# A change to a kernel

A Trainium2 kernel in raw Bass. Each change is traced through the code before it is run; then its result is given, and at the end why.

## The inputs

From the reference program:

~~~python
D_MODEL = 1024
BATCH = 1
SEQ = 1024
DEPTH = 2
CHUNK = 64
N_EVEN = (DEPTH + 1) // 2
N_ODD = DEPTH // 2
RMS_EPS = 1e-6
RWKV_WIDTH = D_MODEL // 2
RWKV_HEAD_DIM = 64
RWKV_HEADS = RWKV_WIDTH // RWKV_HEAD_DIM
RWKV_DECAY_RANK = 64
RWKV_A_RANK = 64
RWKV_GATE_RANK = 128
RWKV_COLS = 3 * RWKV_WIDTH + RWKV_DECAY_RANK + RWKV_A_RANK + RWKV_GATE_RANK
RWKV_GN_EPS = 64e-5
LRU_WIDTH = D_MODEL // 2
LRU_BLOCKS = 8
LRU_BLOCK_DIM = LRU_WIDTH // LRU_BLOCKS
CONV_WIDTH = 4
LRU_C = 8.0
LRU_COLS = 2 * LRU_WIDTH
AB_COLS = RWKV_COLS + LRU_COLS
AB_MIX_WIDTH = RWKV_WIDTH + LRU_WIDTH
HGRN_WIDTH = D_MODEL
HGRN_EXPAND = 128
HGRN_HEADS = HGRN_WIDTH // HGRN_EXPAND
HGRN_COLS = 4 * HGRN_WIDTH
N_GROUPS = 4
EXPERTS_PER_GROUP = 8
N_EXPERTS = N_GROUPS * EXPERTS_PER_GROUP
TOP_K = 2
EXPERT_FF = 512
ROUTE_BLOCK = 128
kernel_name = "hybrid_rwkv7_rglru_hgrn2_hmoe"
~~~

The reference program's inputs, by name, type and shape:

~~~text
x: float32 [1, 1024, 1024]
norm_mix: float32 [2, 1024]
norm_ffn: float32 [2, 1024]
norm_final: float32 [1024]
ab_w_in: float32 [1, 1024, 2816]
rw_mu: float32 [1, 1792]
rw_w0: float32 [1, 512]
rw_w2: float32 [1, 64, 512]
rw_a0: float32 [1, 512]
rw_a2: float32 [1, 64, 512]
rw_g2: float32 [1, 128, 512]
rw_k_k: float32 [1, 512]
rw_k_a: float32 [1, 512]
rw_r_k: float32 [1, 8, 64]
rw_ln_w: float32 [1, 512]
rw_ln_b: float32 [1, 512]
lru_conv_w: float32 [1, 4, 512]
lru_conv_b: float32 [1, 512]
lru_w_a: float32 [1, 8, 64, 64]
lru_b_a: float32 [1, 512]
lru_w_x: float32 [1, 8, 64, 64]
lru_b_x: float32 [1, 512]
lru_lambda: float32 [1, 512]
ab_w_out: float32 [1, 1024, 1024]
c_w_in: float32 [1, 1024, 4096]
c_lower_bound: float32 [2, 1024]
c_norm_w: float32 [1, 1024]
c_w_out: float32 [1, 1024, 1024]
moe_w_group: float32 [2, 1024, 4]
moe_b_group: float32 [2, 4]
moe_w_expert: float32 [2, 1024, 32]
moe_b_expert: float32 [2, 32]
moe_w_gate: float32 [2, 32, 1024, 512]
moe_w_up: float32 [2, 32, 1024, 512]
moe_w_down: float32 [2, 32, 512, 1024]
~~~

## The kernel

This version passes the check below. Parts that the changes do not touch are left out, as marked.

~~~python
from contextlib import ExitStack, contextmanager
import concourse.bass as bass
from concourse import mybir
F32 = mybir.dt.float32
F32R = mybir.dt.float32r
I32 = mybir.dt.int32
U32 = mybir.dt.uint32
ALU = mybir.AluOpType
ACT = mybir.ActivationFunctionType
AX = mybir.AxisListType
P = 128
D = 1024
S = 1024
KT = D // P
TT = S // P
HALF = 512
NH = S // HALF
EPS = 1e-6
W_RW = D // 2
NPAIR = W_RW // P
HD = 64
GN_EPS = 64e-5
AB_COLS = 3 * W_RW + 64 + 64 + 128 + D
AB_TILES = AB_COLS // P
T_R, T_GATE, T_K, T_V, T_WA, T_G, T_XB = 0, 4, 8, 12, 16, 17, 18
RW_TILES = AB_TILES - 8
NCH = S // HD
# ... lines 28 to 34 left out
def take(eng, sem, n=1):
    eng.wait_ge(sem, n)
    eng.sem_inc(sem, -n)
class Chain:
    def __init__(self, eng, sem):
        self.eng, self.sem, self.n = eng, sem, 0
    def __call__(self, ins):
        self.n += 1
        ins.then_inc(self.sem, 1)
        self.eng.wait_ge(self.sem, self.n)
@contextmanager
def phase(nc, c):
    with ExitStack() as ctx:
        sems, tag = [], nc.next_id()
        def sem(name, by_pool_dma=False):
            if by_pool_dma:
                return c.ctx.enter_context(nc.semaphore(f"{name}_{tag}"))
            s = ctx.enter_context(nc.semaphore(name))
            sems.append(s)
            return s
        def sb(name, shape, dt=F32):
            return ctx.enter_context(nc.sbuf_tensor(f"{name}_{tag}", shape, dt))
        yield sem, sb
        with nc.Block() as block:
            @block.gpsimd
            def _(pool):
                for s in sems:
                    pool.sem_clear(s)
def bcast(ap, axis, n):
    ap = ap.unsqueeze(axis)
    shape = list(ap.shape)
    shape[axis] = n
    return ap.to_broadcast(shape)
# ... lines 68 to 70 left out
def mix_in(nc, c, a, proj, h_T, h_low, b):
# ... lines 72 to 74 left out
    ab, bb = b.ab, b.bb
# ... lines 76 to 78 left out
    SLOT = [T_XB, T_XB + 1, T_WA, T_GATE, T_GATE + 1, T_XB + 2, T_XB + 3, T_GATE + 2, T_GATE + 3,
# ... lines 80 to 87 left out
    with phase(nc, c) as (sem, sb):
        x_in = [sem(f"x_in{t}") for t in range(TT)]
        made, gain_in, squared, var_ready, std_ready, hn_ready, turned, h_high_done, h_low_done, order = (
# ... lines 91 to 122 left out
        ps = c.ps
        flat = lambda ap: ap.rearrange("p h n -> p (h n)")
        chunked = lambda ap: ap.rearrange("p (n q) -> p n q", q=HD)
        bank = lambda i: 2 * (i % 2)
        b_za = lambda j: 4
        with nc.Block() as block:
            @block.sync
            def _(sp):
# ... lines 131 to 161 left out
            def _(pool):
# ... lines 163 to 179 left out
                for p in (0, HD):
# ... lines 181 to 183 left out
                    low = c.lower_1[p:p + HD, :].rearrange("p (n h) -> p n h", h=2)
                    keep(low, [[-2, 32], [-1000, 2]], -1, 1)
                    keep(low, [[2, 32], [0, 2]], 1, -1)
                    for i, w in enumerate(LEVELS):
                        up = c.upper[p:p + HD, i, :].rearrange("p (n h q) -> p n h q", h=2, q=w)
# ... lines 189 to 194 left out
            def _(pe):
                def turn(t):
# ... lines 197 to 203 left out
                def project(i, h):
# ... lines 205 to 210 left out
                    tok = slice(h * HALF, (h + 1) * HALF)
# ... lines 212 to 228 left out
                def decay_rate(j):
# ... lines 230 to 235 left out
                    for h in range(NH):
                        tok = slice(h * HALF, (h + 1) * HALF)
# ... lines 238 to 281 left out
            def _(act):
# ... lines 283 to 288 left out
                def high(t):
                    act.wait_ge(turned, t + 1)
                    bk = 4 + 2 * (t % 2)
# ... lines 292 to 297 left out
                def evac(i):
                    act.wait_ge(summed, i + 1)
                    into, src = proj[:, SLOT[i], :], flat(ps[:, bank(i):bank(i) + 2, :])
# ... lines 301 to 342 left out
                def wa_ready():
                    act.wait_ge(mixed, 1)
                    act.activation(proj[0:HD, T_WA, :], proj[0:HD, T_WA, :], ACT.Tanh).then_inc(wa_tanh, 1)
                def decay_rate(j):
                    act.wait_ge(za_summed, j + 1)
                    act.activation(ab[:, j, :], flat(ps[:, 4:6, :]), ACT.Sigmoid, bias=w0[:, j:j + 1]).then_inc(z_done, 1)
                    act.activation(bb[:, j, :], flat(ps[:, 6:8, :]), ACT.Sigmoid, bias=a0[:, j:j + 1]).then_inc(a_done, 1)
# ... lines 350 to 355 left out
                def key_factor(j):
                    act.wait_ge(kk_summed, j + 1)
                    act.wait_ge(a_done, j + 1)
                    act.activation(B4[j], bb[:, j, :], ACT.Identity, scale=k_a[:, j:j + 1], bias=k_a1[:, j:j + 1]).then_inc(mod_done, 1)
# ... lines 360 to 367 left out
                def exps(js):
                    for j in js:
                        act.wait_ge(first_ready, j + 1)
                        act.activation(ab[:, j, :], ab[:, j, :], ACT.Exp, scale=-RATE).then_inc(b3_done, 1)
# ... lines 372 to 388 left out
                for i in range(N):
# ... lines 390 to 424 left out
                    if i == 14:
                        act.wait_ge(mixed, mixed_by[G])
                        act.activation(proj[:, T_G, :], proj[:, T_G, :], ACT.Sigmoid).then_inc(g_done, 1)
# ... lines 428 to 435 left out
            def _(dve):
# ... lines 437 to 440 left out
                def rows(t):
                    dve.wait_ge(std_ready, t + 1)
                    ch(dve.reciprocal(rstd[:, t:t + 1], std[:, t:t + 1]))
                    dve.scalar_tensor_tensor(out=hn[:, t, :], in0=c.res[:, t, :], scalar=rstd[:, t:t + 1], in1=gb,
                                             op0=ALU.mult, op1=ALU.mult).then_inc(hn_ready, 1)
                def low(t):
                    dve.wait_ge(h_high_done, t + 1)
                    bk, tok = 4 + 2 * (t % 2), slice(t * P, (t + 1) * P)
                    dve.tensor_tensor(h_low[:, :, tok], ps[:, bk:bk + 2, :].rearrange("p b (k n) -> p (b k) n", k=4),
                                      h_T[:, :, tok].bitcast(F32), ALU.subtract).then_inc(h_low_done, 1)
# ... lines 451 to 453 left out
                def shift(i):
                    dve.wait_ge(copied, i + 1)
                    into, src = proj[:, SLOT[i], 1:S], flat(ps[:, bank(i):bank(i) + 2, :])[:, 0:S - 1]
# ... lines 457 to 478 left out
                def conv(j):
# ... lines 480 to 483 left out
                    for d in range(1, 4):
                        ins = dve.scalar_tensor_tensor(out=xc[j][:, d:S], in0=xb[:, j, 0:S - d], scalar=cw[:, 3 - d, j:j + 1],
# ... lines 486 to 488 left out
                        else:
                            ins.then_inc(conv_done, 1)
# ... lines 491 to 505 left out
                def decay_sums(js):
# ... lines 507 to 511 left out
                    pair, two = proj[:, T_V + j0:T_V + j0 + 2, :].rearrange("p j (n q) -> p j n q", q=HD), slice(j0, j0 + 2)
                    dve.tensor_copy(mid[:, two], pair[:, :, :, HD // 2 - 1]).then_inc(order, 1)
# ... lines 514 to 517 left out
                    for j in js:
                        ch(dve.tensor_tensor(chunked(B2[j]), chunked(B2[j]), bcast(mid[:, j, :], 2, HD), ALU.subtract))
                        dve.tensor_tensor(ab[:, j, :], B2[j], ab[:, j, :], ALU.subtract).then_inc(first_ready, 1)
                def key_maxima(js):
                    for j in js:
# ... lines 523 to 525 left out
                        bk = 4 + 2 * (j % 2)
                        dve.tensor_scalar(B4[j], flat(ps[:, bk:bk + 2, :]), 1e-24, None, ALU.max).then_inc(kk_max, 1)
                def key_parts(js):
                    for j in js:
                        dve.wait_ge(kk_root, j + 1)
                        ch(dve.tensor_tensor(kk[:, j, :], kk[:, j, :], B4[j], ALU.mult))
                        dve.sem_inc(kk_done_v, 1)
                        ch(dve.tensor_tensor(bb[:, j, :], bb[:, j, :], kk[:, j, :], ALU.mult))
                    for j in js:
                        dve.wait_ge(b3_done, j + 1)
                        dve.scalar_tensor_tensor(out=ab[:, j, :], in0=kk[:, j, :], scalar=-1.0, in1=ab[:, j, :], op0=ALU.mult, op1=ALU.mult)
                        dve.wait_ge(b4_done, j + 1)
                        dve.tensor_tensor(bb[:, j, :], bb[:, j, :], B4[j], ALU.mult)
# ... lines 539 to 544 left out
                for t in range(TT):
                    mean_square(t)
                    if t:
                        low(t - 1)
                    rows(t)
# ... lines 550 to 553 left out
                low(TT - 1)
# ... lines 555 to 571 left out
                    if i == 7:
                        conv(3)
                    if i == 10:
                        power((2, 3))
                    if i == 11:
                        recur((2, 3))
                    if i == 12:
                        decay_sums((0, 1))
                        decay_sums((2, 3))
                    if i == 13:
                        key_maxima((0, 1))
                        key_parts((0, 1))
                    if i == 15:
                        key_maxima((2, 3))
                        key_parts((2, 3))
                    if R0 <= i < V0:
                        queries(i - R0)
def rwkv_chunks(nc, c, proj, b):
    r, k, v = (proj[:, t:t + 4, :] for t in (T_R, T_K, T_V))
    ab, bb = b.ab, b.bb
    y = ab
    NI = 2 * NPAIR
    NTURN = NCH // 2
# ... lines 595 to 858 stand in the diff
    flat = lambda t: t.rearrange("p j s -> p (j s)")
    with phase(nc, c) as (sem, sb):
        names = ("order", "mean_summed", "centred", "squared", "bonus_in", "bonus_summed", "bonus_done", "var_summed",
                 "var_ready", "rstd_done", "ln_done", "g_summed")
        s = {n: sem(n) for n in names}
        bonus, sq, g2 = sb("bonus", [P, NPAIR, S]), sb("squares", [P, NPAIR, S]), sb("g2", [P, W_RW])
        g2_in = sem("g2_in")
        ps = c.ps
        psf = ps[:].rearrange("p b n -> p (b n)")
        with nc.Block() as block:
            @block.sync
            def _(sp):
                sp.dma_start(g2[:], a["rw_g2"][0]).then_inc(g2_in, 16)
            @block.tensor
            def _(pe):
                def head_sums(src, done):
                    for j in range(4):
                        for h in range(NH):
                            last = pe.matmul(ps[:, 2 * j + h, :], c.head_ones[:], src[:, j, h * HALF:(h + 1) * HALF], start=True, stop=True)
                    last.then_inc(s[done], 1)
                head_sums(y, "mean_summed")
                pe.wait_ge(s["bonus_in"], 1)
# ... lines 881 to 887 left out
                for j in range(4):
                    for h in range(NH):
                        last = pe.matmul(ps[:, 2 * j + h, :], g2[:, j * P:(j + 1) * P], proj[:, T_G, h * HALF:(h + 1) * HALF],
                                         start=True, stop=True)
                last.then_inc(s["g_summed"], 1)
            @block.scalar
            def _(act):
                act.wait_ge(s["centred"], 1)
                act.activation(flat(sq[:]), flat(y), ACT.Square).then_inc(s["squared"], 1)
                act.wait_ge(s["var_ready"], 1)
                act.activation(flat(sq[:]), flat(sq[:]), ACT.Ln).then_inc(s["ln_done"], 1)
                act.wait_ge(s["ln_done"], 1)
                act.activation(flat(sq[:]), flat(sq[:]), ACT.Exp, scale=-0.5).then_inc(s["rstd_done"], 1)
            @block.vector
            def _(dve):
                ch = Chain(dve, s["order"])
# ... lines 904 to 906 left out
                dve.sem_inc(s["bonus_in"], 1)
# ... lines 908 to 916 left out
                for j in range(4):
                    dve.tensor_scalar(y[:, j, :], y[:, j, :], b.ln_w[:, j:j + 1], b.ln_b[:, j:j + 1], ALU.mult, ALU.add).then_inc(s["order"], 1)
                ch.n += 4
                dve.wait_ge(s["order"], ch.n)
# ... lines 921 to 923 left out
def moe(nc, c, a, layer, y, w_out, next_gain, fetch=None, h_high=None, h_low=None, out=None):
    gain = a["norm_ffn"][layer]
    last_norm = h_high is None
# ... lines 927 to 932 left out
    with phase(nc, c) as (sem, sb):
# ... lines 934 to 944 left out
        order, summed, group_shift, group_exp, pair_shift, pair_exp, picked, ranked, spread, placed, tables = (
            sem(n) for n in ("order", "summed", "group_shift", "group_exp", "pair_shift", "pair_exp", "picked", "ranked",
# ... lines 947 to 951 left out
        g_done, u_done, silu_ready, hid_ready = sem("g_done"), sem("u_done"), sem("silu_ready"), sem("hid_ready")
        hid_turned, hh_made, hh_ready, hl_ready = sem("hid_turned"), sem("hh_made"), sem("hh_ready"), sem("hl_ready")
        d_done, order_a, order_p, used = sem("d_done"), sem("order_a"), sem("order_p"), sem("used")
        ps = c.ps
# ... lines 956 to 986 left out
        xg = sb("x_rows", [P, D])[:]
# ... lines 988 to 1001 left out
        sel, both, incl, rank, far, rsel = (at[n] for n in ("sel", "sel_both", "counts", "rank", "far", "rank_sel"))
# ... lines 1003 to 1007 left out
        B_P, B_TR, B_L, B_R, B_S, B_T = 0, 5, 4, 5, 6, 7
# ... lines 1009 to 1014 left out
        with nc.Block() as block:
            @block.sync
            def _(sp):
                def expert(b):
                    return sp.value_load(block_expert[0:1, bass.ds(b, 1)], min_val=0, max_val=NE - 1)
                def split_done():
                    take(sp, low_made)
                    sp.sem_inc(w_ready, 1)
                def load(e, pieces, fresh=False):
                    for p in pieces:
# ... lines 1025 to 1027 left out
                        src = w[e if isinstance(e, slice) else bass.ds(e, 1), k0 * P:(k0 + kn) * P].rearrange("e (p k) f -> p (e k) f", k=kn)
                        sp.dma_start(raw[:, p, :].rearrange("p (k f) -> p k f", k=kn), src).then_inc(raw_in[p], 16)
# ... lines 1030 to 1038 left out
                for t in range(TT):
                    sp.wait_ge(hn_ready, t + 1)
                    sp.dma_start(c.rows[t * P:(t + 1) * P, :], hn[:, t % 2, :]).then_inc(rows_in[t % 2], 16)
# ... lines 1042 to 1080 left out
            def _(pool):
# ... lines 1082 to 1104 left out
                def gathered(arrival, landed):
                    pool.wait_ge(arrival, landed)
                    pool.sem_inc(x_ready, 1)
# ... lines 1108 to 1132 left out
            def _(act):
# ... lines 1134 to 1173 left out
                def y_out():
                    take(act, d_done)
                    take(act, y_free)
                    act.copy(yb.rearrange("p (b n) -> p b n", b=2), ps[:, B_Y:B_Y + 2, :]).then_inc(y_ready, 1)
                def step(q, first=False, last=False):
                    if not last:
                        high(range(0, 2))
                        x_high(1 - q)
                        high(range(2, GU))
                    silu()
                    if last:
                        take(act, w_free, 2 * GU)
                    else:
                        high(range(GU, 2 * GU))
                    high(down_p, fresh=first)
                    if not first:
                        y_out()
                    hidden_high()
# ... lines 1192 to 1242 left out
            def _(pe):
                def project(t, h):
# ... lines 1245 to 1249 left out
                    for ys, wp in ((xh, wo_h), (xh, wo_l), (xl, wo_h)):
                        for k in range(KT):
                            ins = pe.matmul(ps[:, B_P + 2 * (t % 2) + h, :], ys[:, t % 2, k, :], wp[:, k, h * HALF:(h + 1) * HALF],
# ... lines 1253 to 1263 left out
                def turn_rows(t):
                    pe.wait_ge(hn_ready, t + 1)
                    if t:
                        pe.wait_ge(copied_a, t)
                        pe.wait_ge(copied_v, t)
                    for h in range(2):
                        for k in range(4):
                            last = pe.transpose(ps[:, B_TR + h, k * P:(k + 1) * P],
                                                hn[:, t % 2, (4 * h + k) * P:(4 * h + k + 1) * P], c.ident[:])
                        last.then_inc(turned, 1)
# ... lines 1274 to 1288 left out
                def triple(bank, high, low, w_h, w_l, first, final, before=None):
                    ins = pe.matmul(ps[:, bank, :], high, w_h, start=first, stop=False)
# ... lines 1291 to 1320 left out
                def step(q, first=False, last=False):
                    take(pe, xh_ready)
                    take(pe, xl_ready)
                    gate_or_up(B_G, 0, q)
                    if not last:
                        turn_x(before=g_done)
                    gate_or_up(B_U, GU, q, before=g_done if last else None)
                    if first:
                        pe.drain().then_inc(u_done, 1)
                    else:
                        down(before=u_done)
                    turn_hidden(before=None if first else d_done)
# ... lines 1333 to 1372 left out
            def _(dve):
# ... lines 1374 to 1388 left out
                def rows(t):
                    dve.wait_ge(std_ready, t + 1)
                    ch(dve.reciprocal(rstd[:, t:t + 1], std[:, t:t + 1]))
                    dve.scalar_tensor_tensor(out=hn[:, t % 2, :], in0=c.res[:, t, :], scalar=rstd[:, t:t + 1], in1=gb,
                                             op0=ALU.mult, op1=ALU.mult).then_inc(hn_ready, 1)
# ... lines 1394 to 1421 left out
                def step(q, last=False):
                    if not last:
                        low(range(0, 2))
                        x_low(1 - q)
                        low(range(2, 2 * GU))
                    hidden()
                    low(down_p)
                    hidden_low()
# ... lines 1430 to 1582 left out
        ps = c.ps
# ... lines 1584 to 1605 left out
            def _(pool):
                assert make_masks(pool) == n_masks
            @block.sync
            def _(sp):
                ORDER = (1, 0, 2, 3)
                sp.dma_start(wt[:], w_t[:, :, ORDER[0] * D:ORDER[0] * D + P]).then_inc(w_in, 16)
                for t, v in ((l0, lower_bound[0]), (l1, lower_bound[1]), (nw, norm_w)):
                    sp.dma_start(t[:], column(v)).then_inc(s["par_in"], 16)
                for m in range(1, 4):
                    take(sp, low_made)
                    sp.sem_inc(w_ready, 1)
                    sp.dma_start(wt[:], w_t[:, :, ORDER[m] * D:ORDER[m] * D + P]).then_inc(w_in, 16)
                with sp.Fori(1, HEADS) as h:
                    for m in range(4):
                        take(sp, low_made)
                        sp.sem_inc(w_ready, 1)
                        c0 = ORDER[m] * D
                        sp.dma_start(wt[:], w_t[:, :, bass.ds(h * P + c0, P)]).then_inc(w_in, 16)
                take(sp, low_made)
                sp.sem_inc(w_ready, 1)
                sp.wait_ge(s["par_in"], 48)
# ... lines 1627 to 1715 left out
                def link(ins):
                    ins.then_inc(s["order_a"], 1)
                    take(act, s["order_a"])
# ... lines 1719 to 1802 left out
                def link(ins):
                    ins.then_inc(s["order"], 1)
                    take(dve, s["order"])
# ... lines 1806 to 1852 left out
                    dve.tensor_tensor(v[:, :, 0:hw], v[:, :, 0:hw], kv[:, :, 0:hw], ALU.mult).then_inc(s["order"], 1)
# ... lines 1854 to 1897 left out
                    dve.sem_inc(s["s_ready"], 1)
# ... lines 1899 to 1932 left out
def trunk(nc, a, out):
    c = Chip()
    with ExitStack() as ctx:
        def sb(name, shape, dt=F32):
            return ctx.enter_context(nc.sbuf_tensor(name, shape, dt))
# ... lines 1938 to 1944 left out
        c.ps = ctx.enter_context(nc.psum_tensor("ps", [P, 8, HALF], F32))
        c.rows = nc.dram_tensor("h_rows", [S, D], F32).ap()
        c.ys = nc.dram_tensor("expert_rows", [2 * S, D], F32).ap()
        with nc.sbuf_tensor("proj", [P, AB_TILES, S], F32) as proj, nc.sbuf_tensor("head_ones", [P, P], F32) as c.head_ones, ExitStack() as mix:
            def mb(name, shape):
                return mix.enter_context(nc.sbuf_tensor(name, shape, F32))
# ... lines 1951 to 1958 left out
            with nc.sbuf_tensor("h_high", [P, KT, S], F32R) as h_T, nc.sbuf_tensor("h_low", [P, KT, S], F32R) as h_low:
# ... lines 1960 to 1966 left out
        with nc.sbuf_tensor("hgrn_y_h", [P, 3 * KT, S], F32):
# ... lines 1968 to 1990 left out
~~~

## The check

Each version is built for the chip and then run in the instruction-level simulator with its race detector on. The run must end, and the outputs must be finite and agree with the reference within bounds. A version can fail by a data race, a semaphore race, a deadlock, NaN or inf, wrong values, a read of memory that it has not written, or a refusal by the build. The simulator fills memory that was never written with NaN and refuses most reads of bytes that still belong to an earlier tile.

## Change 1, to the kernel above

~~~diff
--- before.py
+++ after.py
@@ -595,264 +595,308 @@
     NLV = len(LEVELS) - 1
     W = NPAIR * HD
     with phase(nc, c) as (sem, sb):
-        names = ("staged", "turned_done", "tok_ready", "lt_done", "mt_done", "x_first", "t1_done", "t1_copied",
-                 "dx_done", "x_next", "s_ready", "u_done", "u_copied", "sa_done", "sa_copied", "ds_done", "y_done",
-                 "order", "order_a")
-        s = {n: sem(n) for n in names}
-        AR = sb("stage_ar", [P, 2, 2, NPAIR, 2, HD])
-        tok = sb("row_major", [P, 2, 3, NI, HD])
-        XT = sb("x_inv_t", [P, 2, NI, HD])
-        spare = proj[:, T_XB:T_XB + 4, :].rearrange("p t s -> p (t s)")
-        cut = lambda ap, m: ap.rearrange("p (m i n) -> p m i n", m=m, i=NI)
-        LO = cut(spare[:, 0:NLV * NI * HD], NLV)
-        RB = [sb("masked_rb", [P, NI, HD])[:], cut(spare[:, NLV * NI * HD:6 * NI * HD], 1)[:, 0]]
-        MK = [cut(spare[:, 6 * NI * HD:], 2), cut(sb("masked_k", [P, 2 * NI * HD])[:], 2)]
-        BS, KS, VS = (sb(n, [P, 2, NPAIR, HD]) for n in ("stage_b", "stage_k", "stage_v"))
-        X, T1 = sb("x_inv", [P, NI, HD]), sb("t1", [P, NI, HD])
+        rows_done, tok_ready, lt_done, lt_out, low_out, mt_done, mt_out = (
+            sem(n) for n in ("rows_done", "tok_ready", "lt_done", "lt_out", "low_out", "mt_done", "mt_out"))
+        x_first, lo_done, masks_done, mk_done, order = (sem(n) for n in ("x_first", "lo_done", "masks_done", "mk_done", "order"))
+        t1_done, t1_copied, dx_done, x_next = (sem(n) for n in ("t1_done", "t1_copied", "dx_done", "x_next"))
+        s_ready, u_done, u_copied, sa_done, sa_copied, ds_done, y_done, y_copied = (
+            sem(n) for n in ("s_ready", "u_done", "u_copied", "sa_done", "sa_copied", "ds_done", "y_done", "y_copied"))
+        tok = sb("row_major", [P, 3, 3, NI, HD])
+        XT, X = sb("x_inv_t", [P, 3, NI, HD]), sb("x_inv", [P, 2, NI, HD])
+        LO, T1 = sb("low_levels", [P, NLV, NI, HD]), sb("t1", [P, NI, HD])
+        MK, RB = sb("masked_k", [P, 2, 2, NI, HD]), sb("masked_rb", [P, 2, NI, HD])
+        LT, LW, MT = sb("gram_b", [P, 2, NI, 2, HD]), sb("gram_low", [P, NI, HD]), sb("gram_k", [P, 2, NI, 2, HD])
         U, SA = (sb(n, [P, 2, NPAIR, HD]) for n in ("u_rows", "sa_rows"))
         SS = sb("state", [P, 2, NPAIR, HD])
         sn = sb("state_sum", [P, NPAIR, HD])
         ps = c.ps
         eye = [c.ident[p:p + HD, p:p + HD] for p in (0, HD)]
-        items = [(ci, j) for ci in range(2) for j in range(NPAIR)]
+        halves = ((0, slice(0, HD)), (1, slice(HD, P)))
         rows_of = lambda ap: ap.rearrange("p k (i m n) -> p (k i) m n", m=2, n=HD)
-        mt_rk, lt_rb = rows_of(ps[:, 0:2, :]), rows_of(ps[:, 3:5, :])
-        low = ps[:, 5, :].rearrange("p (i n) -> p i n", n=HD)
-        B_TOK, B_T1, B_DX = (0, 1, 2), (2, 5), (3, 4)
+        gram = rows_of(ps[:, 0:2, :])
+        low = ps[:, 2, :].rearrange("p (i n) -> p i n", n=HD)
+        ROWS = ((k, 2, 2), (v, 0, 0), (bb, 1, 1))
+        t1_at = lambda g: ps[:, 3, g * W:(g + 1) * W]
+        dx_at = lambda g, m: ps[:, 4 + g, m * W:(m + 1) * W]
         o_y, o_sa, o_ds, o_u = ps[:, 6, 0:W], ps[:, 6, W:2 * W], ps[:, 7, 0:W], ps[:, 7, W:2 * W]
-        chunk_items = lambda t, g: t[:, g * NPAIR:(g + 1) * NPAIR, :]
-        def halves():
-            return ((0, slice(0, HD)), (1, slice(HD, P)))
+        of_group = lambda t, g: t[:, g * NPAIR:(g + 1) * NPAIR, :].rearrange("p i n -> p (i n)")
         def js(j):
             return slice(j * HD, (j + 1) * HD)
+        def chunk(f, ci):
+            return slice(f * P + ci * HD, f * P + (ci + 1) * HD)
         with nc.Block() as block:
+            @block.tensor
+            def _(pe):
+                def rows(f, m):
+                    src, bk, _ = ROWS[m]
+                    if f:
+                        pe.wait_ge(low_out if m == 0 else mt_out, f)
+                    for n in range(NI):
+                        ci, j = divmod(n, NPAIR)
+                        for h, q in halves:
+                            last = pe.matmul(ps[q, bk, js(n)], src[q, j, chunk(f, ci)], eye[h], start=True, stop=True)
+                    last.then_inc(rows_done, 1)
+                def gram_b(f, ci):
+                    pe.wait_ge(tok_ready, 3 * f + 2 + ci)
+                    tk = chunk(f, ci)
+                    for j in range(NPAIR):
+                        n = ci * NPAIR + j
+                        for mv, to in ((ab, gram[:, n, 0, :]), (r, gram[:, n, 1, :])):
+                            for h, q in halves:
+                                pe.matmul(to[q], bb[q, j, tk], mv[q, j, tk], start=True, stop=True)
+                        for h, q in halves:
+                            last = pe.matmul(low[q, n], ab[q, j, tk], bb[q, j, tk], start=True, stop=True)
+                    last.then_inc(lt_done, 1)
+                def gram_k(f):
+                    pe.wait_ge(lt_out, 2 * f + 2)
+                    for n in range(NI):
+                        ci, j = divmod(n, NPAIR)
+                        tk = chunk(f, ci)
+                        for m, mv in ((0, ab), (1, r)):
+                            for h, q in halves:
+                                last = pe.matmul(gram[q, n, m, :], k[q, j, tk], mv[q, j, tk], start=True, stop=True)
+                    last.then_inc(mt_done, 1)
+                def t1(f, lv):
+                    pe.wait_ge(lo_done, NLV * f + lv + 1)
+                    if lv == 0:
+                        pe.wait_ge(x_first, f + 1)
+                    for g in range(2):
+                        if lv:
+                            pe.wait_ge(x_next, 2 * (NLV * f + lv) - 1 + g)
+                        for j in range(NPAIR):
+                            for h, q in halves:
+                                n = g * NPAIR + j
+                                last = pe.matmul(t1_at(g)[q, js(j)], LO[q, lv, n, :], X[q, f % 2, n, :], start=True, stop=True)
+                    last.then_inc(t1_done, 1)
+                def dx(f, lv):
+                    pe.wait_ge(t1_copied, NLV * f + lv + 1)
+                    for g in range(2):
+                        for j in range(NPAIR):
+                            for h, q in halves:
+                                n = g * NPAIR + j
+                                if lv < NLV - 1:
+                                    pe.matmul(dx_at(g, 0)[q, js(j)], XT[q, f % 3, n, :], T1[q, n, :], start=True, stop=True)
+                                last = pe.matmul(dx_at(g, 1)[q, js(j)], T1[q, n, :], XT[q, f % 3, n, :], start=True, stop=True)
+                        last.then_inc(dx_done, 1)
+                def u(f, ci):
+                    pe.wait_ge(s_ready, 2 * f + ci + 1)
+                    pe.wait_ge(mk_done, f + 1)
+                    for j in range(NPAIR):
+                        n = ci * NPAIR + j
+                        for h, q in halves:
+                            pe.matmul(o_u[q, js(j)], MK[q, f % 2, 0, n, :], tok[q, f % 3, 0, n, :], start=True, stop=False)
+                            last = pe.matmul(o_u[q, js(j)], ab[q, j, chunk(f, ci)], SS[q, ci, j, :], start=False, stop=True)
+                    last.then_inc(u_done, 1)
+                def sa(f, ci):
+                    pe.wait_ge(u_copied, 2 * f + ci + 1)
+                    pe.wait_ge(x_next, 2 * NLV * (f + 1) - 1 + ci)
+                    if f or ci:
+                        pe.wait_ge(y_copied, 2 * f + ci)
+                    for j in range(NPAIR):
+                        for h, q in halves:
+                            last = pe.matmul(o_sa[q, js(j)], XT[q, f % 3, ci * NPAIR + j, :], U[q, ci, j, :], start=True, stop=True)
+                    last.then_inc(sa_done, 1)
+                def ds(f, ci):
+                    pe.wait_ge(sa_copied, 2 * f + ci + 1)
+                    for j in range(NPAIR):
+                        n = ci * NPAIR + j
+                        for h, q in halves:
+                            pe.matmul(o_ds[q, js(j)], tok[q, f % 3, 1, n, :], SA[q, ci, j, :], start=True, stop=False)
+                            last = pe.matmul(o_ds[q, js(j)], tok[q, f % 3, 2, n, :], tok[q, f % 3, 0, n, :], start=False, stop=True)
+                    last.then_inc(ds_done, 1)
+                def y_rows(f, ci):
+                    pe.wait_ge(sa_copied, 2 * f + ci + 1)
+                    for j in range(NPAIR):
+                        n = ci * NPAIR + j
+                        for h, q in halves:
+                            pe.matmul(o_y[q, js(j)], SS[q, ci, j, :], r[q, j, chunk(f, ci)], start=True, stop=False)
+                            pe.matmul(o_y[q, js(j)], SA[q, ci, j, :], RB[q, f % 2, n, :], start=False, stop=False)
+                            last = pe.matmul(o_y[q, js(j)], tok[q, f % 3, 0, n, :], MK[q, f % 2, 1, n, :], start=False, stop=True)
+                    last.then_inc(y_done, 1)
+                for m in range(3):
+                    rows(0, m)
+                gram_b(0, 0)
+                gram_b(0, 1)
+                gram_k(0)
+                for f in range(NTURN):
+                    nxt, seq = f + 1 < NTURN, f > 0
+                    t1(f, 0)
+                    if seq:
+                        u(f - 1, 0)
+                    if nxt:
+                        rows(f + 1, 0)
+                    dx(f, 0)
+                    if nxt:
+                        rows(f + 1, 1)
+                        rows(f + 1, 2)
+                    t1(f, 1)
+                    if seq:
+                        sa(f - 1, 0)
+                    dx(f, 1)
+                    if nxt:
+                        gram_b(f + 1, 0)
+                    t1(f, 2)
+                    if seq:
+                        ds(f - 1, 0)
+                    dx(f, 2)
+                    if nxt:
+                        gram_b(f + 1, 1)
+                    t1(f, 3)
+                    if seq:
+                        u(f - 1, 1)
+                    dx(f, 3)
+                    if seq:
+                        y_rows(f - 1, 0)
+                    t1(f, 4)
+                    if seq:
+                        sa(f - 1, 1)
+                    if nxt:
+                        gram_k(f + 1)
+                    dx(f, 4)
+                    if seq:
+                        ds(f - 1, 1)
+                        y_rows(f - 1, 1)
+                f = NTURN - 1
+                for ci in range(2):
+                    u(f, ci)
+                    sa(f, ci)
+                    if ci == 0:
+                        ds(f, ci)
+                    y_rows(f, ci)
             @block.scalar
             def _(act):
-                def link(ins):
-                    ins.then_inc(s["order_a"], 1)
-                    take(act, s["order_a"])
-                def stage(turn, f, part):
-                    pairs = [(ab, AR[:, f, :, :, 0, :]), (r, AR[:, f, :, :, 1, :]), (bb, BS), (k, KS), (v, VS)]
-                    copies = [(src, dst, ci) for src, dst in pairs for ci in range(2)]
-                    for src, dst, ci in copies[part::3]:
-                        link(act.copy(dst[:, ci], src[:, :, bass.ds(turn * P + ci * HD, HD)]))
-                    if part == 2:
-                        act.sem_inc(s["staged"], 1)
-                def rows_out(f):
-                    take(act, s["turned_done"])
-                    for m in range(3):
-                        link(act.copy(tok[:, f, m].rearrange("p i n -> p (i n)"), ps[:, B_TOK[m], :]))
-                    act.sem_inc(s["tok_ready"], 1)
-                def t1_out():
-                    for g in range(2):
-                        take(act, s["t1_done"])
-                        act.copy(chunk_items(T1, g).rearrange("p i n -> p (i n)"), ps[:, B_T1[g], 0:W]).then_inc(s["t1_copied"], 1)
-                def u_out(ci):
-                    take(act, s["u_done"])
-                    act.copy(U[:, ci].rearrange("p j n -> p (j n)"), o_u).then_inc(s["u_copied"], 1)
-                def sa_out(ci):
-                    take(act, s["sa_done"])
-                    act.copy(SA[:, ci].rearrange("p j n -> p (j n)"), o_sa).then_inc(s["sa_copied"], 1)
-                def y_out(turn, ci):
-                    take(act, s["y_done"])
-                    link(act.copy(y[:, :, bass.ds(turn * P + ci * HD, HD)], o_y.rearrange("p (j n) -> p j n", j=NPAIR)))
-                def step(f, behind=None, ahead=None, front=True):
-                    seq = behind is not None
-                    if front:
-                        rows_out(f)
+                def tok_out(f, m):
+                    act.wait_ge(rows_done, 3 * f + m + 1)
+                    act.copy(tok[:, f % 3, ROWS[m][2]].rearrange("p i n -> p (i n)"), ps[:, ROWS[m][1], :]).then_inc(tok_ready, 1)
+                def gram_out(f, ci):
+                    act.wait_ge(lt_done, 2 * f + ci + 1)
+                    if f >= 2:
+                        act.wait_ge(masks_done, f - 1)
+                    act.copy(LT[:, f % 2, ci * NPAIR:(ci + 1) * NPAIR].rearrange("p i m n -> p (i m n)"), ps[:, ci, :]).then_inc(lt_out, 1)
+                def low_copy(f):
+                    act.wait_ge(lt_done, 2 * f + 2)
+                    if f:
+                        act.wait_ge(x_first, f)
+                    act.copy(LW[:].rearrange("p i n -> p (i n)"), ps[:, 2, :]).then_inc(low_out, 1)
+                def gram_k_out(f):
+                    act.wait_ge(mt_done, f + 1)
+                    if f >= 2:
+                        act.wait_ge(mk_done, f - 1)
+                    act.copy(MT[:, f % 2].rearrange("p i m n -> p (i m n)"), ps[:, 0:2, :].rearrange("p b n -> p (b n)")).then_inc(mt_out, 1)
+                def t1_out(f, lv):
+                    act.wait_ge(t1_done, NLV * f + lv + 1)
+                    act.copy(T1[:].rearrange("p i n -> p (i n)"), ps[:, 3, :]).then_inc(t1_copied, 1)
+                def u_out(f, ci):
+                    act.wait_ge(u_done, 2 * f + ci + 1)
+                    act.copy(U[:, ci].rearrange("p j n -> p (j n)"), o_u).then_inc(u_copied, 1)
+                def sa_out(f, ci):
+                    act.wait_ge(sa_done, 2 * f + ci + 1)
+                    act.copy(SA[:, ci].rearrange("p j n -> p (j n)"), o_sa).then_inc(sa_copied, 1)
+                def y_out(f, ci):
+                    act.wait_ge(y_done, 2 * f + ci + 1)
+                    act.copy(y[:, :, chunk(f, ci)], o_y.rearrange("p (j n) -> p j n", j=NPAIR)).then_inc(y_copied, 1)
+                for m in range(3):
+                    tok_out(0, m)
+                gram_out(0, 0)
+                low_copy(0)
+                gram_out(0, 1)
+                gram_k_out(0)
+                for f in range(NTURN):
+                    nxt, seq = f + 1 < NTURN, f > 0
+                    t1_out(f, 0)
                     if seq:
-                        u_out(0)
-                        sa_out(0)
-                        y_out(behind, 0)
-                    if front:
-                        t1_out()
+                        u_out(f - 1, 0)
+                    if nxt:
+                        tok_out(f + 1, 0)
+                        tok_out(f + 1, 1)
+                    t1_out(f, 1)
+                    if nxt:
+                        tok_out(f + 1, 2)
                     if seq:
-                        u_out(1)
-                        sa_out(1)
-                    if front:
-                        t1_out()
+                        sa_out(f - 1, 0)
+                    t1_out(f, 2)
+                    if nxt:
+                        gram_out(f + 1, 0)
+                    t1_out(f, 3)
+                    if nxt:
+                        low_copy(f + 1)
                     if seq:
-                        y_out(behind, 1)
-                    if front:
-                        for part in range(NLV - 2):
-                            t1_out()
-                            if ahead is not None:
-                                stage(ahead, 1 - f, part)
-                for part in range(3):
-                    stage(0, 0, part)
-                step(0, ahead=1)
-                with act.Fori(0, NTURN // 2 - 1) as i:
-                    step(1, behind=2 * i, ahead=2 * i + 2)
-                    step(0, behind=2 * i + 1, ahead=2 * i + 3)
-                step(1, behind=NTURN - 2)
-                step(0, behind=NTURN - 1, front=False)
-            @block.tensor
-            def _(pe):
-                def turn_rows():
-                    take(pe, s["staged"])
-                    for m, src in enumerate((VS, BS, KS)):
-                        for n, (ci, j) in enumerate(items):
-                            for h, q in halves():
-                                last = pe.matmul(ps[q, B_TOK[m], js(n)], src[q, ci, j, :], eye[h], start=True, stop=True)
-                    last.then_inc(s["turned_done"], 1)
-                def gram_b(f):
-                    for n, (ci, j) in enumerate(items):
-                        for h, q in halves():
-                            pe.matmul(lt_rb[q, n].rearrange("p m n -> p (m n)"), BS[q, ci, j, :],
-                                      AR[q, f, ci, j].rearrange("p m n -> p (m n)"), start=True, stop=True)
-                            last = pe.matmul(low[q, n], AR[q, f, ci, j, 0, :], BS[q, ci, j, :], start=True, stop=True)
-                    last.then_inc(s["lt_done"], 1)
-                def gram_k(f):
-                    take(pe, s["tok_ready"])
-                    for n, (ci, j) in enumerate(items):
-                        for h, q in halves():
-                            last = pe.matmul(mt_rk[q, n].rearrange("p m n -> p (m n)"), KS[q, ci, j, :],
-                                             AR[q, f, ci, j].rearrange("p m n -> p (m n)"), start=True, stop=True)
-                    last.then_inc(s["mt_done"], 1)
-                def t1(lv):
-                    if lv == 0:
-                        take(pe, s["x_first"])
-                    for g in range(2):
-                        if lv:
-                            take(pe, s["x_next"])
-                        for j in range(NPAIR):
-                            for h, q in halves():
-                                n = g * NPAIR + j
-                                last = pe.matmul(ps[q, B_T1[g], js(j)], LO[q, lv, n, :], X[q, n, :], start=True, stop=True)
-                        last.then_inc(s["t1_done"], 1)
-                def dx(lv, f):
-                    for g in range(2):
-                        take(pe, s["t1_copied"])
-                        for j in range(NPAIR):
-                            for h, q in halves():
-                                n = g * NPAIR + j
-                                if lv < NLV - 1:
-                                    pe.matmul(ps[q, B_DX[g], js(j)], XT[q, f, n, :], T1[q, n, :], start=True, stop=True)
-                                last = pe.matmul(ps[q, B_DX[g], js(NPAIR + j)], T1[q, n, :], XT[q, f, n, :], start=True, stop=True)
-                        last.then_inc(s["dx_done"], 1)
-                def u(f, ci):
-                    take(pe, s["s_ready"])
-                    for j in range(NPAIR):
-                        n = ci * NPAIR + j
-                        for h, q in halves():
-                            pe.matmul(o_u[q, js(j)], MK[f][q, 0, n, :], tok[q, f, 0, n, :], start=True, stop=False)
-                            last = pe.matmul(o_u[q, js(j)], AR[q, f, ci, j, 0, :], SS[q, ci, j, :], start=False, stop=True)
-                    last.then_inc(s["u_done"], 1)
-                def sa(f, ci):
-                    take(pe, s["u_copied"])
-                    for j in range(NPAIR):
-                        for h, q in halves():
-                            last = pe.matmul(o_sa[q, js(j)], XT[q, f, ci * NPAIR + j, :], U[q, ci, j, :], start=True, stop=True)
-                    last.then_inc(s["sa_done"], 1)
-                def ds_y(f, ci):
-                    take(pe, s["sa_copied"])
-                    for j in range(NPAIR):
-                        n = ci * NPAIR + j
-                        for h, q in halves():
-                            pe.matmul(o_ds[q, js(j)], tok[q, f, 1, n, :], SA[q, ci, j, :], start=True, stop=False)
-                            last = pe.matmul(o_ds[q, js(j)], tok[q, f, 2, n, :], tok[q, f, 0, n, :], start=False, stop=True)
-                    last.then_inc(s["ds_done"], 1)
-                    for j in range(NPAIR):
-                        n = ci * NPAIR + j
-                        for h, q in halves():
-                            pe.matmul(o_y[q, js(j)], SS[q, ci, j, :], AR[q, f, ci, j, 1, :], start=True, stop=False)
-                            pe.matmul(o_y[q, js(j)], SA[q, ci, j, :], RB[f][q, n, :], start=False, stop=False)
-                            last = pe.matmul(o_y[q, js(j)], tok[q, f, 0, n, :], MK[f][q, 1, n, :], start=False, stop=True)
-                    last.then_inc(s["y_done"], 1)
-                def step(f, seq=True, front=True):
-                    g = 1 - f
-                    if front:
-                        turn_rows()
+                        u_out(f - 1, 1)
+                    if nxt:
+                        gram_out(f + 1, 1)
+                    t1_out(f, 4)
                     if seq:
-                        u(g, 0)
-                        take(pe, s["x_next"], 2)
-                    if front:
-                        gram_b(f)
+                        y_out(f - 1, 0)
+                        sa_out(f - 1, 1)
+                    if nxt:
+                        gram_k_out(f + 1)
                     if seq:
-                        sa(g, 0)
-                    if front:
-                        gram_k(f)
-                    if seq:
-                        ds_y(g, 0)
-                    if front:
-                        t1(0)
-                    if seq:
-                        u(g, 1)
-                    if front:
-                        dx(0, f)
-                    if seq:
-                        sa(g, 1)
-                    if front:
-                        t1(1)
-                    if seq:
-                        ds_y(g, 1)
-                    if front:
-                        dx(1, f)
-                        for lv in range(2, NLV):
-                            t1(lv)
-                            dx(lv, f)
-                step(0, seq=False)
-                with pe.Fori(0, NTURN // 2 - 1):
-                    step(1)
-                    step(0)
-                step(1)
-                step(0, front=False)
+                        y_out(f - 1, 1)
+                f = NTURN - 1
+                for ci in range(2):
+                    u_out(f, ci)
+                    sa_out(f, ci)
+                    y_out(f, ci)
             @block.vector
             def _(dve):
-                def link(ins):
-                    ins.then_inc(s["order"], 1)
-                    take(dve, s["order"])
+                ch = Chain(dve, order)
                 ident64 = b.ident64
-                fl = lambda t: t.rearrange("p i n -> p (i n)")
                 up = lambda lv: bcast(c.upper[:, lv, :], 1, NI)
-                def masks_b(f):
-                    take(dve, s["lt_done"])
-                    link(dve.tensor_tensor(X[:], low, bcast(c.lower_1, 1, NI), ALU.mult))
-                    link(dve.tensor_tensor(X[:], X[:], bcast(ident64, 1, NI), ALU.add))
-                    link(dve.tensor_tensor(XT[:, f], lt_rb[:, :, 0, :], up(0), ALU.mult))
-                    link(dve.tensor_tensor(XT[:, f], XT[:, f], bcast(ident64, 1, NI), ALU.add))
-                    for lv in range(NLV):
-                        dve.tensor_tensor(LO[:, lv], lt_rb[:, :, 0, :], up(lv + 1), ALU.mult)
-                    link(dve.tensor_tensor(RB[f], lt_rb[:, :, 1, :], bcast(c.strict_incl[:, 1, :], 1, NI), ALU.mult))
-                    dve.sem_inc(s["x_first"], 1)
-                def masks_k(f):
-                    take(dve, s["mt_done"])
+                def x_start(f):
+                    dve.wait_ge(low_out, f + 1)
+                    ch(dve.tensor_tensor(X[:, f % 2], LW[:], bcast(c.lower_1, 1, NI), ALU.mult))
+                    dve.tensor_tensor(X[:, f % 2], X[:, f % 2], bcast(ident64, 1, NI), ALU.add).then_inc(x_first, 1)
+                def xt_start(f):
+                    dve.wait_ge(lt_out, 2 * f + 2)
+                    ch(dve.tensor_tensor(XT[:, f % 3], LT[:, f % 2, :, 0, :], up(0), ALU.mult))
+                    dve.tensor_tensor(XT[:, f % 3], XT[:, f % 3], bcast(ident64, 1, NI), ALU.add)
+                def level(f, lv):
+                    dve.tensor_tensor(LO[:, lv], LT[:, f % 2, :, 0, :], up(lv + 1), ALU.mult).then_inc(lo_done, 1)
+                def masks_r(f):
+                    dve.tensor_tensor(RB[:, f % 2], LT[:, f % 2, :, 1, :], bcast(c.strict_incl[:, 1, :], 1, NI), ALU.mult).then_inc(masks_done, 1)
+                    dve.wait_ge(mt_out, f + 1)
                     for m in range(2):
-                        link(dve.tensor_tensor(MK[f][:, m], mt_rk[:, :, m, :], bcast(c.strict_incl[:, m, :], 1, NI), ALU.mult))
-                def x_add(lv, f):
+                        ins = dve.tensor_tensor(MK[:, f % 2, m], MT[:, f % 2, :, m, :], bcast(c.strict_incl[:, m, :], 1, NI), ALU.mult)
+                    ins.then_inc(mk_done, 1)
+                def x_add(f, lv):
                     for g in range(2):
-                        take(dve, s["dx_done"])
+                        dve.wait_ge(dx_done, 2 * (NLV * f + lv) + g + 1)
                         if lv < NLV - 1:
-                            x = fl(chunk_items(X, g))
-                            link(dve.tensor_tensor(x, x, ps[:, B_DX[g], 0:W], ALU.add))
-                        xt = fl(chunk_items(XT[:, f], g))
-                        dve.tensor_tensor(xt, xt, ps[:, B_DX[g], W:2 * W], ALU.add).then_inc(s["x_next"], 1)
-                def state(turn, ci):
-                    take(dve, s["ds_done"])
-                    link(dve.tensor_tensor(sn[:], SS[:, ci], o_ds.rearrange("p (j n) -> p j n", j=NPAIR), ALU.add))
-                    stepc = b.step[:, :, bass.ds(2 * turn + ci, 1)].to_broadcast([P, NPAIR, HD])
-                    dve.tensor_tensor(SS[:, 1 - ci], sn[:], stepc, ALU.mult).then_inc(s["s_ready"], 1)
-                def step(f, behind=None, front=True):
-                    if front:
-                        masks_b(f)
-                    if behind is not None:
-                        state(behind, 0)
-                    if front:
-                        masks_k(f)
-                        x_add(0, f)
-                    if behind is not None:
-                        state(behind, 1)
-                    if front:
-                        for lv in range(1, NLV):
-                            x_add(lv, f)
-                link(dve.memset(SS[:, 0], 0.0))
-                dve.sem_inc(s["s_ready"], 1)
-                step(0)
-                with dve.Fori(0, NTURN // 2 - 1) as i:
-                    step(1, behind=2 * i)
-                    step(0, behind=2 * i + 1)
-                step(1, behind=NTURN - 2)
-                step(0, behind=NTURN - 1, front=False)
+                            xg = of_group(X[:, f % 2], g)
+                            dve.tensor_tensor(xg, xg, dx_at(g, 0), ALU.add)
+                        xt = of_group(XT[:, f % 3], g)
+                        dve.tensor_tensor(xt, xt, dx_at(g, 1), ALU.add).then_inc(x_next, 1)
+                def state(f, ci):
+                    dve.wait_ge(ds_done, 2 * f + ci + 1)
+                    ch(dve.tensor_tensor(sn[:], SS[:, ci], o_ds.rearrange("p (j n) -> p j n", j=NPAIR), ALU.add))
+                    stepc = b.step[:, :, 2 * f + ci:2 * f + ci + 1].to_broadcast([P, NPAIR, HD])
+                    dve.tensor_tensor(SS[:, 1 - ci], sn[:], stepc, ALU.mult).then_inc(s_ready, 1)
+                dve.memset(SS[:, 0], 0.0).then_inc(s_ready, 1)
+                x_start(0)
+                xt_start(0)
+                level(0, 0)
+                for f in range(NTURN):
+                    nxt, seq = f + 1 < NTURN, f > 0
+                    level(f, 1)
+                    x_add(f, 0)
+                    level(f, 2)
+                    level(f, 3)
+                    x_add(f, 1)
+                    level(f, 4)
+                    if seq:
+                        state(f - 1, 0)
+                    x_add(f, 2)
+                    masks_r(f)
+                    x_add(f, 3)
+                    if nxt:
+                        x_start(f + 1)
+                    x_add(f, 4)
+                    if nxt:
+                        xt_start(f + 1)
+                        level(f + 1, 0)
+                    if seq:
+                        state(f - 1, 1)
+                state(NTURN - 1, 0)
 def rwkv_finish(nc, c, a, proj, b):
     r, k, v = (proj[:, t:t + 4, :] for t in (T_R, T_K, T_V))
     y = b.ab
~~~

### Trace

1. The hunks, in order.
 - Semaphores: 19 names become 24, counted upward instead of consumed by `take`.
 - SBUF: the `AR`, `BS`, `KS`, `VS` staging and the `spare` views in proj go. `tok` and `XT` get three slots; `X`, `LT`, `MT`, `MK`, `RB` get two; `LO`, `T1`, `LW` get one.
 - PSUM: banks 0-1 hold grams and the v/bb rows, bank 2 holds `low` and the k rows, bank 3 t1, banks 4-5 dx, bank 6 y/sa, bank 7 ds/u.
 - PE, ACT and DVE streams are rewritten, unrolled over `NTURN` = 8, with `NLV` = 5 (`t1(f, 4)` is last). PE reads r, k, v, ab, bb in place.

2. Space. Old buffers sum to 8+12+4+2+4+6+2+2+4+2+1 = 47 KiB. New ones: tok 18, XT 6, X 4, LO 10, T1 2, MK 8, RB 4, LT 8, LW 2, MT 8, U/SA 4, SS 2, sn 1 = 77 KiB. proj is 22 x 4 = 88 KiB and `c.res` is 32. Do `ab` and `bb` add 32 more, giving 229? In `mix_in`, proj, `c.res`, `h_T` and `h_low` already take 88+32+64 = 184 KiB; 32 more would be 216, above the roughly 208 usable that the Trainium skill's SBUF page gives, and that version builds. So `ab`/`bb` must share bytes with something counted, though their allocation is left out. Then the new total is about 197 KiB plus small constants. It appears to fit, but it cannot be closed in bytes; this remains the main doubt.

3. Startup. PE issues `rows(0, 0..2)`; ACT `tok_out` raises `tok_ready` to 3. `gram_b(0,0)` needs 2 (k in bank 2 and v in bank 0 copied), `gram_b(0,1)` needs 3 (bb in bank 1 copied). Gram items 0-3 lie in bank 0 and 4-7 in bank 1, so `gram_out(0,0)` reads bank 0 while PE writes banks 1 and 2. `low_copy(0)` waits for `lt_done` 2. `gram_k(0)` waits for `lt_out` 2, both banks drained. DVE passes `x_start` at `low_out` 1 and `xt_start` at `lt_out` 2. No circular wait.

4. Bank reuse, middle turn f=3. `rows(4,0)` writes bank 2 after `low_out` 4, which is `low_copy(3)`. `rows(4,1)` and `rows(4,2)` write banks 0 and 1 after `mt_out` 4, which is `gram_k_out(3)`. `gram_b(4,0)` needs `tok_ready` 14, the fourteenth copy being `tok_out(4,1)`; `gram_b(4,1)` needs 15. Every shared bank is drained first.

5. Banks 3-5. `t1` writes both groups of bank 3 and increments once; ACT copies all 512 columns. The next t1 follows `dx`, which waited for `t1_copied`. `dx` rewrites bank 4+g: within a turn, t1 waited for both `x_next` values. Across turns, does `dx(4,0)` meet `x_add(3,4)` still reading? `t1(4,0)` waits for `lo_done` 21, raised by `level(4,0)`, issued on DVE after `x_add(3,4)`. VectorE is strict FIFO by the skill's PSUM page, so the reads are over.

6. Counts for x. `x_add(f,lv)` group g waits for 2(5f+lv)+g+1. At f=0, lv=0 that is 1 and 2; at f=7, lv=4 it is 79 and 80, and PE makes 80. `sa(7,0)` wants `x_next` 79 and `sa(7,1)` wants 80. Both are reachable.

7. Banks 6 and 7. `sa(f,ci)` waits for `y_copied` 2f+ci, so ACT has finished o_y before PE writes o_sa in bank 6; `y_rows` waits for `sa_copied`. In bank 7, `u(f,ci)` waits for `s_ready` 2f+ci+1, after DVE read o_ds; `ds` comes after `sa_copied`, hence after `u_copied`. Each start=True group finishes for its j and half before the next start, so clearing bank bits loses no partial sum.

8. Does `y = ab` overwrite live input now that PE reads `ab` directly? `y_out(f,ci)` waits for `y_done`, which follows `gram_b(f)`, `gram_k(f)` and `u(f,ci)` on PE, where matmuls complete in order. Reads concurrent with it are of chunks f+1 at other columns. The overwritten chunk has no later reader here.

9. Ring slots. `tok[(f+1)%3]` held turn f-2, last read by `y_rows(f-2,1)` at the end of PE turn f-1, before `rows(f+1,0)`. `XT[(f+1)%3]` was last read by `sa(f-2,1)`, older than the `dx_done` values DVE has met. `RB`/`MK[f%2]` are rewritten after `x_add(f,2)`, whose dx follows `y_rows(f-2,1)`. For f=4, `LT` waits for `masks_done` 3 in `gram_out(4,*)`: turns 0-2 finished. `MT` waits for `mk_done` likewise. `LW` waits for `x_first`.

10. DVE read-after-write on its own results, which the skill says the DRAIN does not make safe. `x_start`, `xt_start` and `state` link the first op with `ch`. X adds are unmarked, but the XT add behind them raises `x_next`, and the next x_add waits on a dx that needed it. The initial XT add is followed by `level(f,0)`; `dx(f,0)` depends on that `lo_done`.

11. Deadlock, turn f=3. `u(2,0)` needs `s_ready` 5, from `state(1,1)` at the end of DVE turn 2, fed by `ds(1,1)` at the end of PE turn 2. `state(2,0)` sits before `x_add(3,2)`; `ds(2,0)` sits before `dx(3,2)`. `x_start(4)` precedes `x_add(3,4)`, needing `gram_b(4,1)`, ahead of `t1(3,3)`, and `low_copy(4)` after `t1_out(3,3)`. `sa(2,1)` needs `y_out(2,0)`, placed after `t1_out(3,4)`, whose t1 precedes `sa(2,1)`. `gram_k(4)` needs `gram_out(4,1)`, before `t1_out(3,4)`. All orders agree.

12. Tail. `s_ready` reaches 1+14 = 15 in the loop and 16 from `state(7,0)`, which `u(7,1)` wants. `ds(7,1)` is omitted, and no `state(7,1)` waits for it. Each semaphore is incremented by one engine only and cleared after the block. `SS[:,1]` is written by `state(0,0)` before `u(0,1)`; `SS[:,0]` is memset.

13. Arithmetic and legality. `ROWS` puts v, bb, k in tok 0, 1, 2, as `ds` and `u` use them. DVE takes one PSUM input per op, and writes go to SBUF. The gram orientation and masks match the removed code.

14. Weighing: no ordering or value fault emerged. The riskiest new access is ACT writing `y` into `ab` while PE reads it; `y_done` behind `u(f,ci)` closes it. The residual risk is space, whose deciding allocations are left out. The forecast is a pass.

Verdict before the run: it passes the check (chance of passing: 82 in 100).

### Result

The version passed the check.

## Why change 1 passed

A near version failed with a data race:

~~~text
PsumBankConflict: PSUM bank conflict (core 0): Activation READ(ps) and the earlier PE WRITE(ps) both use PSUM bank 3, partitions 0-31, and nothing orders them: the earlier instruction is PE instruction #1319 and engine Activation is only synchronized with PE instructions through #1312.
Prior Instruction I-2447 :  PE Matmult out=[dt.float32@ps_set+1984:[[4096, 64], [1, 64]]] in=[dt.float32@x_inv_2296_set+448:[[1024, 64], [1, 64]], dt.float32@low_levels_2296_set+448:[[2560, 64], [1, 64]]] start_tensor_calc=True stop_tensor_calc=True tile_size=(64, 64) tile_position=(0, 0) 
[cut]
~~~

From that version to this one:

~~~diff
--- before.py
+++ after.py
@@ -668,8 +668,8 @@
                                 n = g * NPAIR + j
                                 last = pe.matmul(t1_at(g)[q, js(j)], LO[q, lv, n, :], X[q, f % 2, n, :], start=True, stop=True)
-                        last.then_inc(t1_done, 1)
+                    last.then_inc(t1_done, 1)
                 def dx(f, lv):
+                    pe.wait_ge(t1_copied, NLV * f + lv + 1)
                     for g in range(2):
-                        pe.wait_ge(t1_copied, 2 * (NLV * f + lv) + g + 1)
                         for j in range(NPAIR):
                             for h, q in halves:
@@ -691,4 +691,6 @@
                     pe.wait_ge(u_copied, 2 * f + ci + 1)
                     pe.wait_ge(x_next, 2 * NLV * (f + 1) - 1 + ci)
+                    if f or ci:
+                        pe.wait_ge(y_copied, 2 * f + ci)
                     for j in range(NPAIR):
                         for h, q in halves:
@@ -705,6 +707,4 @@
                 def y_rows(f, ci):
                     pe.wait_ge(sa_copied, 2 * f + ci + 1)
-                    if f or ci:
-                        pe.wait_ge(y_copied, 2 * f + ci)
                     for j in range(NPAIR):
                         n = ci * NPAIR + j
@@ -785,7 +785,6 @@
                     act.copy(MT[:, f % 2].rearrange("p i m n -> p (i m n)"), ps[:, 0:2, :].rearrange("p b n -> p (b n)")).then_inc(mt_out, 1)
                 def t1_out(f, lv):
-                    for g in range(2):
-                        act.wait_ge(t1_done, 2 * (NLV * f + lv) + g + 1)
-                        act.copy(of_group(T1, g), t1_at(g)).then_inc(t1_copied, 1)
+                    act.wait_ge(t1_done, NLV * f + lv + 1)
+                    act.copy(T1[:].rearrange("p i n -> p (i n)"), ps[:, 3, :]).then_inc(t1_copied, 1)
                 def u_out(f, ci):
                     act.wait_ge(u_done, 2 * f + ci + 1)
~~~

The place most likely to break is PSUM bank 3. The removed code kept the two `t1` groups in separate banks, `B_T1 = ... (2, 5)`. The new `t1_at` puts both in bank 3, columns 0-255 and 256-511. Disjoint columns do not help: the skill's PSUM page and the message both treat a bank and its partitions as the unit that needs ordering.

The passing version raises `last.then_inc(t1_done, 1)` once, after both groups. ACT then copies the whole bank with one wait, `act.wait_ge(t1_done, NLV * f + lv + 1)`. Before the next `t1` can rewrite the bank, `dx` has waited for `t1_copied`.

The near version raised `t1_done` per group and copied per group, so ACT could read group 0 while PE wrote group 1. The message fits. Offset 1984 is 3 x 512 + 448, so bank 3 at column 448. `x_inv` +448 and `low_levels` +448 give n = 7, the last item of group 1, in X slot 0 and level 0. ACT was synchronized through PE #1312; #1319 is seven matmuls later, inside the eight of group 1. That the ACT read is the group 0 copy is likely, since its operands are cut off.

Banks 4 and 5 keep the dx groups apart, so a per-group `dx_done` is safe there.

On a chip. No chip run of this version is shown, and a pass in the simulator leaves that open.

The trace in hindsight. The forecast was right. Step 5 covers the printed conflict in bank 3: one increment after both groups, one copy of bank 3, and `t1_copied` before the next rewrite; the `y_copied` wait in `sa`, which the diff also moves, is step 7's. Step 14 ranked the `y` write into `ab` as riskiest, while the near run shows bank 3 was the more fragile place.

Step 8 is false in "Reads concurrent with it are of chunks f+1": it holds inside the loop, where `u(f + 1, 0)` can overlap `y_out(f, 1)` and `sa(f, 1)` holds PE until `y_out(f, 0)` is done, but in the tail `u(7, 1)` can overlap `y_out(7, 0)` in the same f. The columns are still disjoint.

Step 2 rested on left-out allocations: its "about 197 KiB" assumes `ab` and `bb` overlap buffers still counted. The pass settles only that the total fits.

To carry over. When two groups that used separate PSUM banks are packed into one bank, check that the consumer on another engine waits for the last write of both groups, or that the producer waits for the consumer's read of the first group before it writes the second, because a semaphore on the first group alone does not order that read against the second group's write in the shared bank and its partitions.
